# A change to a kernel

A Trainium2 kernel in raw Bass. Each change is traced through the code before it is run; then its result is given, and at the end why.

## The inputs

From the reference program:

~~~python
D_MODEL = 1024
BATCH = 1
SEQ = 1024
DEPTH = 2
DEC_BATCH = 8
DEC_SEQ = 1
PAST_LEN = 2048
PAGE_SIZE = 128
N_MIXERS = 2
HEAD_DIM = 64
RWKV_HEADS = D_MODEL // HEAD_DIM
DECAY_LORA = 64
AAA_LORA = 64
GATE_LORA = 128
N_MIX_VEC = 6
ATT_HEADS = D_MODEL // HEAD_DIM
KV_HEADS = 4
GROUP = ATT_HEADS // KV_HEADS
WINDOW = 128
ATT_BLOCK = 128
ROPE_DIM = HEAD_DIM // 4
ROPE_THETA = 500000.0
D_FF = 4 * D_MODEL
N_RWKV = (DEPTH + N_MIXERS - 1) // N_MIXERS
N_ATTN = DEPTH // N_MIXERS
NORM_EPS = 1e-6
LNX_EPS = 64e-5
N_ADA = 6
kernel_name = 'rwkv7_swa_sink_hybrid_decode_step'
~~~

The reference program's inputs, by name, type and shape:

~~~text
x_prompt: float32 [1, 1024, 1024]
x_sample: float32 [8, 1, 1024]
c_prompt: float32 [1, 1024]
c_sample: float32 [8, 1024]
state_wkv: float32 [1, 8, 16, 64, 64]
state_shift: float32 [1, 8, 1024]
cache_k: float32 [1, 8, 128, 4, 64]
cache_v: float32 [1, 8, 128, 4, 64]
norm1_g: float32 [2, 1024]
norm2_g: float32 [2, 1024]
ada_w: float32 [2, 1024, 6144]
ada_b: float32 [2, 6144]
mlp_up: float32 [2, 1024, 4096]
mlp_down: float32 [2, 4096, 1024]
final_g: float32 [1024]
rw_mix: float32 [1, 6, 1024]
rw_wr: float32 [1, 1024, 1024]
rw_wk: float32 [1, 1024, 1024]
rw_wv: float32 [1, 1024, 1024]
rw_wo: float32 [1, 1024, 1024]
rw_w0: float32 [1, 1024]
rw_w1: float32 [1, 1024, 64]
rw_w2: float32 [1, 64, 1024]
rw_a0: float32 [1, 1024]
rw_a1: float32 [1, 1024, 64]
rw_a2: float32 [1, 64, 1024]
rw_g1: float32 [1, 1024, 128]
rw_g2: float32 [1, 128, 1024]
rw_kk: float32 [1, 1024]
rw_ka: float32 [1, 1024]
rw_rk: float32 [1, 16, 64]
rw_lnx_g: float32 [1, 1024]
rw_lnx_b: float32 [1, 1024]
at_wqkv: float32 [1, 1024, 1536]
at_bqkv: float32 [1, 1536]
at_wo: float32 [1, 1024, 1024]
at_sink: float32 [1, 16]
~~~

## The kernel

This version passes the check below. Parts that the changes do not touch are left out, as marked.

~~~python
from contextlib import ExitStack, contextmanager
import numpy as np
import concourse.bass as bass
from concourse import mybir
F32 = mybir.dt.float32
F32R = mybir.dt.float32r
ALU = mybir.AluOpType
ACT = mybir.ActivationFunctionType
AX = mybir.AxisListType.X
D = 1024
DB = D // 128
SEQ = 1024
DEC = 8
NV = 1 + DEC
TOK = SEQ + DEC
NT = 3
TT = TOK // NT
HD = 64
# ... lines 19 to 24 stand in the diff
WIN = 128
EPS = 1e-6
LNX_EPS = 64e-5
DECAY_SCALE = float(np.exp(-0.5))
SCALE = HD ** -0.5
# ... lines 30 to 34 left out
PARAM_AT = {}
# ... lines 36 to 38 left out
        PARAM_AT[_name] = _at
# ... lines 40 to 76 left out
class Chain:
    def __init__(self, eng, sem, per=0, i=0, base=0):
        self.eng, self.sem, self.n = eng, sem, 0
        self.start = i * per + base
        self.per = per
    def link(self, ins):
        ins.then_inc(self.sem, 1)
        self.n += 1
        self.eng.wait_ge(self.sem, self.start + self.n)
class Net:
    def semaphore(self, name):
# ... lines 88 to 91 left out
    net.sems = []
# ... lines 93 to 97 left out
def blk(ap, i):
    return ap[:, bass.ds(i, 1), :].rearrange("p a n -> p (a n)")
def build(nc, io):
    with ExitStack() as root:
        net = Net()
        net.nc, net.io = nc, io
        def sb(name, shape, dt=F32):
            return root.enter_context(nc.sbuf_tensor(name, shape, dt))
        net.const = sb("const", [128, CONST_N])
        net.param = sb("param", [128, 3 * 128])
        net.mod = sb("mod", [128, 2 * N_ADA * DB, NV])
        net.csil = sb("c_silu", [128, DB, 32])
        net.gain = sb("gain", [128, 5, DB, NV])
        def scratch(name, shape):
            return nc.dram_tensor(name, shape, F32).ap()
        net.scratch = scratch
        net.x_saved = scratch("x_saved", [128, DB, TOK])
        net.hx_saved = scratch("hx_saved", [128, DB, 1 + TOK])
        net.sL, net.sLm, net.sA, net.sG, net.sRt, net.sAt, net.sBt, net.sKt, net.sBS, net.sBV = (
            scratch("scr_" + n, [DB, 128, TOK]) for n in ("L", "Lm", "A", "G", "Rt", "At", "Bt", "Kt", "BS", "BV"))
# ... lines 118 to 124 stand in the diff
            net.pend = rwkv.enter_context(nc.sbuf_tensor("pend", [128, DB, NCH], F32))
            net.Ps = rwkv.enter_context(nc.sbuf_tensor("Ps", [128, DB, DEC], F32))
            with ExitStack() as mixed:
                net.hx = mixed.enter_context(nc.sbuf_tensor("hx", [128, DB, 1 + TOK], F32))
                with ExitStack() as first:
                    net.X = first.enter_context(nc.sbuf_tensor("X0", [128, DB, TOK], F32))
# ... lines 131 to 147 left out
        net.X = sb("X", [128, DB, TOK])
# ... lines 149 to 154 left out
        with ExitStack() as ops:
            operands(net, ops, "at", False)
            with ExitStack() as heads:
                def hb(name, shape):
                    return heads.enter_context(nc.sbuf_tensor(name, shape, F32))
# ... lines 160 to 177 left out
def operands(net, ctx, tag, with_weights=True):
    nc = net.nc
    net.HH = ctx.enter_context(nc.sbuf_tensor(f"{tag}_HH", [128, DB, TOK], F32R))
    net.HL = ctx.enter_context(nc.sbuf_tensor(f"{tag}_HL", [128, DB, TOK], F32R))
# ... lines 182 to 185 left out
    net.wraw = ctx.enter_context(nc.sbuf_tensor(f"{tag}_wraw", [128, 2, DB, 128], F32))
    net.wH = ctx.enter_context(nc.sbuf_tensor(f"{tag}_wH", [128, 2, DB, 128], F32R))
    net.wL = ctx.enter_context(nc.sbuf_tensor(f"{tag}_wL", [128, 2, DB, 128], F32R))
# ... lines 189 to 191 left out
class Ada:
# ... lines 193 to 197 left out
        self.net = net
        sem = lambda name: net.semaphore(f"{tag}_{name}")
# ... lines 200 to 205 left out
    def load(self, sp, g, layer, column):
        for k in range(DB):
            sp.wait_ge(self.s_used, g * DB + k + 1)
            w = self.net.io["ada_w"][bass.ds(layer, 1), k * 128:(k + 1) * 128, bass.ds(column, self.GROUP)]
            sp.dma_start(self.ring[:, k % self.SLOTS, :], w.rearrange("a p n -> p (a n)")).then_inc(self.s_w[k % self.SLOTS], 16)
# ... lines 211 to 220 left out
    def turn(self, pe, g):
        pe.wait_ge(self.s_strip, g + 2)
        pe.wait_ge(self.s_mod, g + 1)
        for r in range(4):
            ins = pe.transpose(self.accT[:, r, :], self.strip[:, r * 128:(r + 1) * 128], c_(self.net, "ident"))
        ins.then_inc(self.s_accT, 1)
# ... lines 227 to 238 left out
def make_gain(dve, net, slot, done):
    layer = slot // 2
    scale = mod_part(net, layer, (1, 4)[slot % 2])
# ... lines 242 to 244 left out
def stage_start(net):
    nc, io = net.nc, net.io
    with ExitStack() as ctx:
        def sb(name, shape, dt=F32):
            return ctx.enter_context(nc.sbuf_tensor(name, shape, dt))
        def sem(name):
            return net.semaphore(name)
        rows = sb("param_rows", [128, 3, 128])
# ... lines 253 to 258 left out
        tp = [ctx.enter_context(nc.psum_tensor(f"tp{i}", [128, 4, 128], F32)) for i in range(2)]
        s_const, s_param, s_c, s_x = sem("s_const"), sem("s_param"), sem("s_c"), sem("s_x")
# ... lines 261 to 263 left out
        s_dv = sem("s_dv")
        ident = c_(net, "ident")
# ... lines 266 to 355 left out
class Norm:
    def __init__(self, net, ctx, tag, gain, shift, keep=None, split=True, sq=None, rs=None, ps=None):
        nc = net.nc
        self.net, self.gain, self.shift, self.keep, self.split = net, gain, shift, keep, split
        sem = lambda name: net.semaphore(f"{tag}_{name}")
        self.sq = ctx.enter_context(nc.sbuf_tensor(f"{tag}_sq", [128, 2, TOK], F32)) if sq is None else sq
        self.rs = ctx.enter_context(nc.sbuf_tensor(f"{tag}_rs", [128, TOK], F32)) if rs is None else rs
        self.ps = ctx.enter_context(nc.psum_tensor(f"{tag}_ps", [128, NT, 512], F32)) if ps is None else ps
        self.s_sq, self.s_used, self.s_sum = sem("sq"), sem("sq_used"), sem("sum")
        self.s_mean, self.s_root, self.s_rs = sem("mean"), sem("root"), sem("rs")
        self.s_xn, self.s_h, self.s_hi, self.s_lo = sem("xn"), sem("h"), sem("hi"), sem("lo")
        self.s_smp, self.s_dv = sem("smp"), sem("dv")
    def pe(self, pe):
        ones = c_(self.net, "ones")
        for b in range(DB):
            pe.wait_ge(self.s_sq, b + 1)
            for n in range(NT):
                ins = pe.matmul(self.ps[:, n, 0:TT], ones, self.sq[:, b % 2, n * TT:(n + 1) * TT], start=(b == 0), stop=(b == DB - 1))
            ins.then_inc(self.s_used, 1)
    def act(self, act):
        net = self.net
# ... lines 377 to 394 left out
        net = self.net
# ... lines 396 to 418 left out
    def low(self, dve, b):
        net = self.net
        dve.wait_ge(self.s_hi, b + 1)
        dve.wait_ge(self.s_h, b + 1)
        dve.tensor_tensor(net.HL[:, b, :], self.h(b)[:, 0:TOK], net.HH[:, b, :].bitcast(F32), ALU.subtract).then_inc(self.s_lo, 1)
class Panels:
    LOW0, DONE0 = 2, 2 * NT
    def __init__(self, net, ctx, tag, cols=128):
        nc = net.nc
        self.net, self.cols = net, cols
        sem = lambda name: net.semaphore(f"{tag}_{name}")
        self.acc = ctx.enter_context(nc.psum_tensor(f"{tag}_acc", [128, NT, 512], F32))
        self.landed = [sem("landed0"), sem("landed1")]
        self.high, self.low = sem("high"), sem("low")
        self.done, self.free = sem("acc_done"), sem("acc_free")
    def load(self, sp, p, s, src, cols=None):
        sp.wait_ge(self.low, p + 1)
        sp.dma_start(self.net.wraw[:, s, :, 0:cols or self.cols], src).then_inc(self.landed[s], 16)
    def split(self, pool, p, s, i, cols=None):
        net = self.net
# ... lines 439 to 446 left out
    def multiply(self, pe, p, s, hi, lo, ready=None, free=None):
        net = self.net
# ... lines 449 to 462 left out
    def multiply_by_block(self, pe, p, s, cols, lo, used, before=None):
        net = self.net
# ... lines 465 to 483 left out
    X = blk(net.X, m)
# ... lines 485 to 487 left out
        ins = dve.scalar_tensor_tensor(out=X[:, a:z], in0=pan.acc[:, n, 0:z - a], scalar=blk(gate, m)[:, 0:1], in1=X[:, a:z], op0=ALU.mult, op1=ALU.add)
# ... lines 489 to 499 left out
        def sb(name, shape, dt=F32):
            return ctx.enter_context(nc.sbuf_tensor(f"mlp{layer}_{name}", shape, dt))
        def sem(name):
            return net.semaphore(f"mlp{layer}_{name}")
# ... lines 504 to 506 left out
        smp = sb("smp", [128, DEC])
# ... lines 508 to 570 left out
def row(scratch, b):
    return scratch[bass.ds(b, 1)].rearrange("a p t -> p (a t)")
# ... lines 573 to 576 left out
        sem = lambda name: net.semaphore(f"rn_{name}")
# ... lines 578 to 580 left out
        s_in, s_tp, s_prev, s_last, s_out, s_zero = sem("in"), sem("tp"), sem("prev"), sem("last"), sem("out"), sem("zero")
        ident = c_(net, "ident")
# ... lines 583 to 621 left out
    def __init__(self, net, ctx, tag, which, buf=None, hx=None):
        self.net, self.at, self.hx = net, PARAM_AT["rw_mix"] + 8 * which, hx
        sem = lambda name: net.semaphore(f"{tag}_{name}")
        self.buf = ctx.enter_context(net.nc.sbuf_tensor(f"{tag}_xm", [128, 2, TOK], F32)) if buf is None else buf
        self.s_hx = [sem("hx0"), sem("hx1")] if hx is not None else None
        self.s_d, self.s_xm, self.s_hi, self.s_lo = sem("d"), sem("xm"), sem("hi"), sem("lo")
    def load(self, act, b):
        act.dma_start(self.hx[:, b % 2, :], self.net.hx_saved[:, b]).then_inc(self.s_hx[b % 2], 16)
# ... lines 630 to 639 left out
        net = self.net
        def low(b):
            dve.wait_ge(self.s_hi, b + 1)
            dve.tensor_tensor(net.HL[:, b, :], self.buf[:, b % 2, :], net.HH[:, b, :].bitcast(F32), ALU.subtract).then_inc(self.s_lo, 1)
# ... lines 644 to 659 left out
        self.net, self.which = net, which
        sem = lambda name: net.semaphore(f"{tag}_{name}")
        self.buf = ctx.enter_context(net.nc.sbuf_tensor(f"{tag}_xm", [128, 2, TOK], F32))
        self.s_d, self.s_xm, self.s_hi, self.s_lo, self.s_used = sem("d"), sem("xm"), sem("hi"), sem("lo"), sem("used")
# ... lines 664 to 675 left out
        net = self.net
# ... lines 677 to 690 left out
        def sb(name, shape, dt=F32):
            return ctx.enter_context(nc.sbuf_tensor(f"lora_{name}", shape, dt))
        def sem(name):
            return net.semaphore(f"lora_{name}")
# ... lines 695 to 700 left out
        s_w2, s_in, s_ps, s_out, s_dv, s_ready = sem("w2"), sem("inner"), sem("ps"), sem("out"), sem("dv"), sem("ready")
# ... lines 702 to 791 left out
        def sb(name, shape, dt=F32):
            return ctx.enter_context(nc.sbuf_tensor(f"r_{name}", shape, dt))
        def sem(name):
            return net.semaphore(f"r_{name}")
# ... lines 796 to 852 left out
        def sb(name, shape, dt=F32):
            return ctx.enter_context(nc.sbuf_tensor(f"k_{name}", shape, dt))
        def sem(name):
            return net.semaphore(f"k_{name}")
# ... lines 857 to 859 left out
        k, sq, inv, am, bq, bs = (sb(n, [128, TOK]) for n in ("k", "sq", "inv", "am", "bq", "bs"))
# ... lines 861 to 866 left out
        s_sq, s_exp, s_ln, s_inv, s_bsev = sem("sq"), sem("exp"), sem("ln"), sem("inv"), sem("bsev")
        s_m, s_out, s_bq, s_dv = sem("max"), sem("out"), sem("bonus"), sem("dv")
# ... lines 869 to 878 left out
            def body(b, s, i):
                pan.load(sp, b, s, panel_of(w, b * 128))
                sp.wait_ge(s_out, b + 1)
                sp.wait_ge(s_M, b + 1)
                sp.wait_ge(s_st[s], i * 48 + 48)
                for buf, src in ((A, net.sA), (L, net.sL), (Lm, net.sLm), (Rt, net.sRt)):
                    sp.dma_start(buf[:, s, :], row(src, b)).then_inc(s_ld[s], 16)
# ... lines 886 to 908 left out
            def squares(b):
                pe.wait_ge(s_bsev, b + 1)
                for n in range(NT):
                    pe.wait_ge(s_sq, b * NT + n + 1)
                    ins = pe.matmul(ps[:, n, 0:TT], headsum, sq[:, n * TT:(n + 1) * TT], start=True, stop=True)
                ins.then_inc(s_ss, 1)
# ... lines 915 to 1033 left out
def stage_v(net):
    nc, io = net.nc, net.io
    with ExitStack() as ctx:
        def sb(name, shape, dt=F32):
            return ctx.enter_context(nc.sbuf_tensor(f"v_{name}", shape, dt))
        def sem(name):
            return net.semaphore(f"v_{name}")
# ... lines 1041 to 1045 left out
        tb = [ctx.enter_context(nc.psum_tensor(f"v_tb{i}", [128, 4, 128], F32)) for i in range(3)]
        s_bs, s_v, s_bv, s_bvst = [sem("bs0"), sem("bs1")], sem("v"), sem("bv"), [sem("bvst0"), sem("bvst1")]
        s_t, s_tev, s_vst, s_M, s_z, s_diag, s_zst = sem("t"), sem("tev"), sem("vst"), sem("M"), sem("z"), sem("diag"), sem("zst")
# ... lines 1049 to 1053 left out
        ident = c_(net, "ident")
# ... lines 1055 to 1060 left out
            def body(b, s, i, ada_from=None):
                sp.wait_ge(s_bvst[s], i * 16 + 16)
                sp.dma_start(bs[:, s, :], row(net.sBS, b)).then_inc(s_bs[s], 16)
                if not (isinstance(b, int) and b == DB - 1):
                    pan.load(sp, b + 1, 1 - s, panel_of(w, b * 128 + 128))
                if ada_from:
                    ada.load(sp, b - A0, *ada_from)
# ... lines 1068 to 1088 left out
            def body(b, s, i):
                pan.split(pool, b, s, i)
                if not (isinstance(b, int) and b == 0):
                    product(b - 1, 1 - s, i + s - 1)
# ... lines 1093 to 1095 left out
        def _(pe):
            def turn(b, s):
# ... lines 1098 to 1106 left out
            def body(b, s, with_ada=False):
                pan.multiply(pe, b, s, net.HH, net.HL, ready=(mix.s_lo, 1))
                if with_ada:
                    ada.multiply(pe, b - A0)
                if not (isinstance(b, int) and b == 0):
                    turn(b - 1, 1 - s)
                if with_ada:
                    ada.turn(pe, b - A0)
# ... lines 1115 to 1207 left out
class Samples:
    ROWS = HD // NCH
    LINKS = 9
    def __init__(self, net, ctx):
        nc = net.nc
        self.net = net
        def sb(name, shape):
            return ctx.enter_context(nc.sbuf_tensor(f"step_{name}", shape, F32))
        sem = lambda name: net.semaphore(f"step_{name}")
        self.cols = sb("cols", [128, 4, DB, DEC])
        self.rows = sb("rows", [DEC, 5, D])
# ... lines 1219 to 1222 left out
        self.s_in, self.s_S, self.s_t, self.s_tev = sem("in"), sem("S"), sem("t"), sem("tev")
        self.s_rows, self.s_vec, self.s_dv, self.s_out = sem("rows"), sem("vec"), sem("dv"), sem("out")
    def load(self, sp):
        net = self.net
        for i, src in enumerate((net.sAt, net.sRt, net.sBt, net.sKt)):
            sp.dma_start(self.cols[:, i], src[:, :, SEQ:TOK].rearrange("b p t -> p b t")).then_inc(self.s_in, 16)
        sp.dma_start(self.S[:], net.io["state_wkv"][0].rearrange("s h i j -> (s h) i j")).then_inc(self.s_S, 16)
        sp.dma_start(self.vec[:, 5, :], net.sV[SEQ:TOK].rearrange("s (h d) -> (s h) d", d=HD)).then_inc(self.s_vec, 16)
    def turn(self, pe, banks):
        pe.wait_ge(self.s_in, 64)
        for n in range(10):
            i, h = n // 2, n % 2
            if n >= 2:
                pe.wait_ge(self.s_tev, n - 1)
# ... lines 1237 to 1239 left out
            ins.then_inc(self.s_t, 1)
        pe.wait_ge(self.s_tev, 10)
    def spread(self, act, banks):
        for n in range(10):
            act.wait_ge(self.s_t, n + 1)
            act.activation(self.rows[:, n // 2, (n % 2) * 512:(n % 2) * 512 + 512].rearrange("s (q c) -> s q c", q=4), banks[n % 2][0:DEC], ACT.Copy).then_inc(self.s_tev, 1)
        act.wait_ge(self.s_tev, 10)
        act.dma_start(self.net.sSmp.rearrange("i s c -> s i c"), self.rows[:]).then_inc(self.s_rows, 16)
        act.wait_ge(self.s_rows, 16)
        for i in range(5):
            act.dma_start(self.vec[:, i, :], self.net.sSmp[i].rearrange("s (h d) -> (s h) d", d=HD)).then_inc(self.s_vec, 16)
    def step(self, dve, c, part):
# ... lines 1252 to 1255 left out
        rows = bass.ds(c * self.ROWS, self.ROWS)
# ... lines 1257 to 1268 left out
        assert len(work) == self.LINKS
        reads_last = (0, 2, 3, 4, 5, 6, 7, 8)
        for n in range(3 * part, 3 * part + 3):
            if n in reads_last:
                dve.wait_ge(self.s_dv, c * self.LINKS + n + 1)
            work[n]().then_inc(self.s_dv, 1)
# ... lines 1275 to 1281 stand in the diff
    Q = DB // 2
    BODY = 4
    with ExitStack() as ctx:
        def sb(name, shape, dt=F32):
            return ctx.enter_context(nc.sbuf_tensor(f"c_{name}", shape, dt))
        def sem(name):
            return net.semaphore(f"c_{name}")
        ARI = sb("ARI", [128, 2, DB, 3, 2, C])
        BK = sb("BK", [128, 2, 2, 2, DB, 128])
        Z = sb("Z", [128, 2, 2, DB, C])
        V = sb("V", [128, 2, 2, DB, 128])
        G = sb("G", [128, 2, DB, 5, C])
# ... lines 1294 to 1300 stand in the diff
        smp = Samples(net, ctx)
        s_zero, s_zero2, s_ld = sem("zero"), sem("zero2"), [sem("ld0"), sem("ld1")]
# ... lines 1303 to 1308 stand in the diff
        lt_at, le_at = CONST_AT["lt"], CONST_AT["le"]
        maskK = net.const[:, lt_at:lt_at + 192].unsqueeze(1).unsqueeze(1).to_broadcast([128, 2, 2, 192])
        maskB = net.const[:, le_at:le_at + 128].unsqueeze(1).to_broadcast([128, 4, 128])
# ... lines 1312 to 1314 left out
        def chunks(eng, work):
            with eng.Fori(0, NCH // BODY - 1) as i:
                for k in range(BODY):
# ... lines 1318 to 1323 stand in the diff
            sp.wait_ge(s_zero, 4)
            sp.wait_ge(s_zero2, 2)
            with sp.Fori(0, NCH // BODY) as i:
                for s in range(2):
                    two = i * 2 + s
                    sp.wait_ge(s_Y, two * 2 + 1)
                    t = bass.ds(two * 2 * C, 2 * C)
                    for n, src in enumerate((net.sAt, net.sRt)):
                        sp.dma_start(ARI[:, s, :, n].rearrange("p b c t -> p b (c t)"), src[:, :, t].rearrange("b p t -> p b t")).then_inc(s_ld[s], 16)
                    for n, src in enumerate((net.sBt, net.sKt)):
                        for h in range(2):
                            r = slice(64 * h, 64 * h + 64)
                            for c in range(2):
                                sp.dma_start(BK[r, s, c, n, :, r], src[:, r, bass.ds(two * 2 * C + c * C, C)].rearrange("b p t -> p b t")).then_inc(s_ld[s], 16)
                    for c in range(2):
                        rows = net.sV[bass.ds(two * 2 * C + c * C, C)].rearrange("t (b h d) -> h t b d", h=2, d=HD)
                        for h in range(2):
                            r = slice(64 * h, 64 * h + 64)
                            sp.dma_start(V[r, s, c, :, r], rows[h]).then_inc(s_ld[s], 16)
                    sp.dma_start(Z[:, s].rearrange("p c b t -> p (c b) t"), net.sT[bass.ds(two * 2, 2)].rearrange("c b p t -> p (c b) t")).then_inc(s_ld[s], 16)
            smp.store(sp)
        @block.gpsimd
        def _(pool):
# ... lines 1347 to 1349 left out
            def work(c, k, i, last):
                s, cc = k // 2, k % 2
                decay = net.pend[:, :, bass.ds(c, 1)]
                pool.wait_ge(s_S, c + 1)
                pool.wait_ge(s_D, c + 1)
# ... lines 1355 to 1366 stand in the diff
                h = b % 2
                return pe.matmul(out[64 * h:64 * h + 64, b // 2, :], lhsT, rhs, start=start, stop=stop, skip_group_check=True, tile_position=(0, 64 * h))
# ... lines 1369 to 1379 left out
            def chunk(c, k, i, last):
                s, cc, g = k // 2, k % 2, k % 2
                pe.wait_ge(s_S, c + 1)
                pe.wait_ge(s_Ua, c + 1)
                pe.wait_ge(s_Ud, c + 1)
# ... lines 1385 to 1393 left out
                pe.wait_ge(s_Ua, c + 2)
                pe.wait_ge(s_Ud, c + 2)
# ... lines 1396 to 1398 left out
                pe.wait_ge(s_Yev, c + 1)
# ... lines 1400 to 1403 left out
                pe.wait_ge(s_Sa, c + 2)
                pe.wait_ge(s_Sd, c + 2)
                for b in range(DB):
                    ins = mm(pD, b, G[:, g, b, 1, :], SA[:, b, :], False, True)
                ins.then_inc(s_D, 1)
                for b in range(DB):
                    mm(pY, b, G[:, g, b, 3, :], V[:, s, cc, b, :], False, False)
                    ins = mm(pY, b, G[:, g, b, 0, :], SA[:, b, :], False, True)
# ... lines 1412 to 1421 stand in the diff
                for q in range(4):
                    ins = pe.transpose(pT[:, q, :], S[:, 4 * n + q, :], ident)
# ... lines 1424 to 1427 left out
                yield out[r, h::2, r], src[64 * h:64 * h + 64, :, r]
        @block.scalar
# ... lines 1430 to 1455 stand in the diff
            act.wait_ge(s_Tev, 3)
# ... lines 1457 to 1464 stand in the diff
            for buf in (BK[:, 0], U[:], SA[:], S[:]):
                dve.memset(buf, 0.0).then_inc(s_zero, 1)
# ... lines 1467 to 1480 stand in the diff
                dve.tensor_tensor(G[:, g, b, 0:2].rearrange("p b i t -> p b (i t)"), pB[:], maskB, ALU.mult).then_inc(s_Gev, 1)
                dve.tensor_tensor(G[:, g, b, 2:5].rearrange("p (q b) i t -> p q b (i t)", q=2), pK[:, :, 0:384].rearrange("p q (b x) -> p q b x", b=2), maskK, ALU.mult).then_inc(s_Gev, 1)
            def work(c, k, i, last):
# ... lines 1484 to 1487 left out
                ins.then_inc(s_Ud, 1)
                if not last:
# ... lines 1490 to 1500 stand in the diff
                    for (o, p), (d, _) in zip(halves(h, S, pD), halves(h, Sd, pD)):
                        ins = dve.tensor_tensor(o, p, d, ALU.add)
                ins.then_inc(s_S, 1)
# ... lines 1504 to 1514 stand in the diff
        self.pan = Panels(net, ctx, tag)
        self.smp = ctx.enter_context(net.nc.sbuf_tensor(f"{tag}_smp", [128, DEC], F32))
        self.s_smp = net.semaphore(f"{tag}_smp")
    def sp(self, sp):
        with sp.Fori(0, DB // 2) as j:
            for s in range(2):
                self.load(sp, j, s)
    def load(self, sp, j, s):
        self.pan.load(sp, j * 2 + s, s, panel_of(self.w, j * 256 + s * 128))
# ... lines 1524 to 1527 left out
    def pe(self, pe, ready=None):
        with pe.Fori(0, DB // 2) as j:
            for s in range(2):
                self.pan.multiply(pe, j * 2 + s, s, self.net.HH, self.net.HL, ready=ready)
    def dve_start(self, dve):
        dve.sem_inc(self.pan.low, self.pan.LOW0)
        dve.sem_inc(self.pan.done, self.pan.DONE0)
        dve.sem_inc(self.pan.free, NT)
    def dve(self, dve):
        with dve.Fori(0, DB // 2) as j:
            for s in range(2):
                m = j * 2 + s
                add_gated(dve, self.net, self.pan, m, m, self.gate, self.smp[:], self.pan.free, self.s_smp, m)
def stage_rwkv_out(net):
    nc, io = net.nc, net.io
    with ExitStack() as ctx:
        def sb(name, shape, dt=F32):
            return ctx.enter_context(nc.sbuf_tensor(f"o_{name}", shape, dt))
# ... lines 1546 to 1582 stand in the diff
        @block.gpsimd
        def _(pool):
# ... lines 1585 to 1655 stand in the diff
    nc, io = net.nc, net.io
    with ExitStack() as ctx:
        def sb(name, shape, dt=F32):
            return ctx.enter_context(nc.sbuf_tensor(f"q_{name}", shape, dt))
        def sem(name):
            return net.semaphore(f"q_{name}")
# ... lines 1662 to 1666 left out
        ps = ctx.enter_context(nc.psum_tensor("q_ps", [128, NT, 512], F32))
        norm = Norm(net, ctx, "qn", net.gain[:, 2], mod_part(net, 1, 0), sq=kv, rs=cos, ps=ps)
        tb = [ctx.enter_context(nc.psum_tensor(f"q_tb{i}", [128, 4, 128], F32)) for i in range(2)]
        s_ang, s_x, s_t, s_tev, s_sw, s_rot, s_dv, s_kd = sem("ang"), sem("x"), sem("t"), sem("tev"), sem("sw"), sem("rot"), sem("dv"), sem("kd")
        s_vd = sem("vd")
        ident, swap = c_(net, "ident"), c_(net, "swap")
# ... lines 1673 to 1678 left out
        def _(sp):
            for p in range(2):
                pan.load(sp, p, p, panel_of(w, v_at + p * 128))
            sp.wait_ge(norm.s_lo, DB)
# ... lines 1683 to 1695 left out
        def _(pe):
            def turn(v):
# ... lines 1698 to 1718 left out
            def body(b, s, i):
                pan.multiply(pe, b + 4, s, net.HH, net.HL)
                if isinstance(b, int) and b == 0:
                    partners(3, kv[:, 1, :])
                else:
                    partners(b + 3, blk(net.Q, b - 1))
# ... lines 1725 to 1785 left out
def stage_attend_samples(net):
    nc, io = net.nc, net.io
    with ExitStack() as ctx:
        def sb(name, shape, dt=F32):
            return ctx.enter_context(nc.sbuf_tensor(f"as_{name}", shape, dt))
        def sem(name):
            return net.semaphore(f"as_{name}")
# ... lines 1793 to 1795 left out
        ST, PT = sb("ST", [WIN, 128]), sb("PT", [WIN, 128])
        R = sb("R", [128, WIN + 1])
# ... lines 1798 to 1801 left out
        tb = [ctx.enter_context(nc.psum_tensor(f"as_tb{i}", [128, 4, 128], F32)) for i in range(2)]
        pST, pR, pB, pO, pK, pKs = (ctx.enter_context(nc.psum_tensor(f"as_p{i}", [128, 512], F32)) for i in range(6))
        s_ck, s_cv, s_sink, s_zero, s_out = sem("ck"), sem("cv"), sem("sink"), sem("zero"), sem("out")
        s_t, s_tev, s_q, s_ST, s_STev, s_R, s_dv = sem("t"), sem("tev"), sem("q"), sem("ST"), sem("STev"), sem("R"), sem("dv")
        s_e, s_P, s_PT, s_PTev, s_O, s_k, s_kev = sem("e"), sem("P"), sem("PT"), sem("PTev"), sem("O"), sem("k"), sem("kev")
        s_hi = sem("hi")
        ident, ones = c_(net, "ident"), c_(net, "ones")
# ... lines 1809 to 1826 left out
        def _(pe):
# ... lines 1828 to 1835 left out
            def turn(s):
                if s >= 2:
                    pe.wait_ge(s_tev, s - 1)
                for k in range(KV):
                    ins = pe.transpose(tb[s % 2][:, k, :], ck[:, s, k].rearrange("w a d -> w (a d)"), ident)
                ins.then_inc(s_t, 1)
# ... lines 1842 to 1925 left out
    TILES = SEQ // 128
    with ExitStack() as ctx:
        def sb(name, shape, dt=F32):
            return ctx.enter_context(nc.sbuf_tensor(f"at_{name}", shape, dt))
        def sem(name):
            return net.semaphore(f"at_{name}")
# ... lines 1932 to 1937 left out
        pT = ctx.enter_context(nc.psum_tensor("at_pT", [128, 4, 2, 128], F32))
        pO = [ctx.enter_context(nc.psum_tensor(f"at_pO{i}", [128, 2, 128], F32, )) for i in range(2)]
        s_qs, s_vs, s_zero = sem("qs"), sem("vs"), sem("zero")
        s_in, s_s, s_sev, s_nm, s_e, s_P = sem("in"), sem("s"), sem("sev"), sem("nm"), sem("e"), sem("P")
        s_t, s_tev, s_o, s_hi, s_lo, s_dv, s_dv2 = sem("t"), sem("tev"), sem("o"), sem("hi"), sem("lo"), sem("dv"), sem("dv2")
        ident = c_(net, "ident")
# ... lines 1944 to 1995 left out
            def turn(t, k):
                n, first = keys(t)
                pe.wait_ge(s_P, t * KV + k + 1)
                pe.wait_ge(s_tev, t * KV + k + 1)
                for g in range(4):
                    for j in range(n):
                        ins = pe.transpose(pT[:, g, j, :], S[:, k % 2, g, j * 128:(j + 1) * 128], ident)
                ins.then_inc(s_t, 1)
# ... lines 2004 to 2034 left out
            def turned(t, k):
                n, first = keys(t)
                act.wait_ge(s_t, t * KV + k + 1)
                act.wait_ge(s_o, t * KV + k + 1)
                act.activation(PT[:, :, 0:n, :], pT[:, :, 0:n, :], ACT.Copy).then_inc(s_tev, 1)
# ... lines 2040 to 2085 left out
            def low(t, k):
                dve.wait_ge(s_hi, t * KV + k + 1)
                o = lambda x: x[:, 2 * k:2 * k + 2, bass.ds(t * 128, 128)]
                dve.tensor_tensor(o(net.HL), pO[k % 2][:], o(net.HH).bitcast(F32), ALU.subtract).then_inc(s_lo, 1)
# ... lines 2090 to 2104 left out
        proj = Project(net, ctx, "aop", io["at_wo"][0], mod_part(net, 1, 2))
# ... lines 2106 to 2117 left out
        rows = ctx.enter_context(nc.sbuf_tensor("f_rows", [128, 2, D], F32))
        zero = ctx.enter_context(nc.sbuf_tensor("f_zero", [128, DB, NV], F32))
        norm = Norm(net, ctx, "fn", net.gain[:, 4], zero[:], keep=y, split=False)
        tb = [ctx.enter_context(nc.psum_tensor(f"f_tb{i}", [128, 4, 128], F32)) for i in range(4)]
        s_zero, s_t, s_tev, s_out = net.semaphore("f_zero"), net.semaphore("f_t"), net.semaphore("f_tev"), [net.semaphore("f_out0"), net.semaphore("f_out1")]
        ident = c_(net, "ident")
        TILES = SEQ // 128
        block = ctx.enter_context(nc.Block())
        def over_tiles(eng, body):
            with eng.Fori(0, TILES // 2) as i:
                for s in range(2):
                    body(i * 2 + s, s, i, 128)
            body(TILES, 0, TILES // 2, DEC)
# ... lines 2131 to 2146 left out
            def turn(t, s, i, n):
                for h in range(2):
                    pe.wait_ge(s_tev, t * 2 + h + 1)
                    for q in range(4):
                        ins = pe.transpose(tb[2 * s + h][0:n, q, :], y[:, 4 * h + q, t * 128:t * 128 + n], ident)
                    ins.then_inc(s_t, 1)
# ... lines 2153 to 2158 left out
            def body(t, s, i, n):
                act.wait_ge(s_out[s], i * 16 + 16)
                for h in range(2):
                    act.wait_ge(s_t, t * 2 + h + 1)
                    act.activation(rows[0:n, s, h * 512:(h + 1) * 512].rearrange("p (q c) -> p q c", q=4), tb[2 * s + h][0:n], ACT.Copy).then_inc(s_tev, 1)
# ... lines 2164 to 2192 left out
~~~

## The check

Each version is built for the chip and then run in the instruction-level simulator with its race detector on. The run must end, and the outputs must be finite and agree with the reference within bounds. A version can fail by a data race, a semaphore race, a deadlock, NaN or inf, wrong values, a read of memory that it has not written, or a refusal by the build. The simulator fills memory that was never written with NaN and refuses most reads of bytes that still belong to an earlier tile. The race detector takes semaphore waits and drains, with what follows from them, as order. Queue order serves between TensorE's matmuls and transposes, except in the row-tile case below; on another engine it does not order a compute instruction's write after an earlier compute instruction's read, whatever the distance. It also counts as data races, when nothing orders them, two engines on one PSUM bank and 32-partition quadrant, reads included; two matmuls from different row tiles of one tiling mode into one bank and quadrant; and two Pool instructions in which different Q7 cores both read or both write the same 16 partitions, the cores being counted from each operand's start partition. A wait on an engine's compute instruction covers its earlier compute instructions. Most reads of SBUF or PSUM bytes last written under another tensor's name are refused, padding included.

## Change 1, to the kernel above

~~~diff
--- before.py
+++ after.py
@@ -19,6 +19,8 @@
 HEADS = D // HD
 C = 64
 NCH = SEQ // C
+Y_LAG = 3
+Y_PAD = Y_LAG + 1
 N_ADA = 6
 FF_GROUPS = 4
 KV = 4
@@ -118,7 +120,8 @@
         net.sM = scratch("scr_M", [NCH, DB, 128, C])
         net.sT = scratch("scr_T", [NCH, DB, 128, C])
         net.sV = scratch("scr_V", [TOK, D])
-        net.sY = scratch("scr_Y", [TOK, D])
+        net.sY = scratch("scr_Y", [DEC, D])
+        net.sYc = scratch("scr_Yc", [DB, 128, Y_PAD * C + SEQ])
         net.sSmp = scratch("scr_Smp", [5, DEC, D])
         with ExitStack() as rwkv:
             net.sprev = rwkv.enter_context(nc.sbuf_tensor("sprev", [128, DB, DEC], F32))
@@ -1275,7 +1278,7 @@
     def store(self, sp):
         sp.wait_ge(self.s_dv, NCH * self.LINKS + 1)
         sp.dma_start(self.net.io["out_wkv_sample"][0].rearrange("s h i j -> (s h) i j"), self.S[:]).then_inc(self.s_out, 16)
-        sp.dma_start(self.net.sY[SEQ:TOK].rearrange("s (h d) -> (s h) d", d=HD), self.y[:]).then_inc(self.s_out, 16)
+        sp.dma_start(self.net.sY.rearrange("s (h d) -> (s h) d", d=HD), self.y[:]).then_inc(self.s_out, 16)
         sp.wait_ge(self.s_out, 32)
 def stage_scan(net):
     nc, io = net.nc, net.io
@@ -1294,7 +1297,10 @@
         S, U, SA = sb("S", [128, DB, 128]), sb("U", [128, DB, 128]), sb("SA", [128, DB, 128])
         Sd = sb("Sd", [128, DB, 128])
         eye = sb("eye", [128, C])
-        Y = sb("Y", [128, 2, Q, 128])
+        Y = sb("Y", [128, BODY, Q, 128])
+        ysq = sb("ysq", [128, Q * 2, HD])
+        ym, yv = sb("ym", [128, Q * 2]), sb("yv", [128, Q * 2])
+        Yt = sb("Yt", [128, 2, DB, 2, C])
         St = sb("St", [128, DB, 128])
         pU, pSA, pD, pY, pB, pT = (ctx.enter_context(nc.psum_tensor(f"c_p{n}", [128, Q, 128], F32)) for n in ("U", "A", "D", "Y", "B", "T"))
         pK = ctx.enter_context(nc.psum_tensor("c_pK", [128, 2, 512], F32))
@@ -1303,6 +1309,8 @@
         s_U, s_SA, s_D, s_Y, s_G, s_Gev = sem("U"), sem("SA"), sem("D"), sem("Y"), sem("G"), sem("Gev")
         s_Ua, s_Ud, s_Sa, s_Sd, s_S = sem("Ua"), sem("Ud"), sem("Sa"), sem("Sd"), sem("S")
         s_dec, s_dS, s_eye = sem("dec"), sem("dS"), sem("eye")
+        s_ym, s_yc, s_ysq, s_yv, s_yr, s_yi, s_yn = sem("ym"), sem("yc"), sem("ysq"), sem("yv"), sem("yr"), sem("yi"), sem("yn")
+        s_yT, s_yTe, s_ydv, s_yz = sem("yT"), sem("yTe"), sem("ydv"), sem("yz")
         s_Yev, s_yst = sem("Yev"), [sem("yst0"), sem("yst1")]
         s_T, s_Tev, s_out = sem("T"), sem("Tev"), sem("out")
         ident = c_(net, "ident")
@@ -1318,6 +1326,8 @@
                     work(i * BODY + k, k, i, False)
             for k in range(BODY):
                 work(NCH - BODY + k, k, NCH // BODY - 1, k == BODY - 1)
+        heads = lambda y: y.rearrange("p q (a d) -> p (q a) d", a=2)
+        each = lambda x: x.unsqueeze(2).to_broadcast([128, Q * 2, HD])
         @block.sync
         def _(sp):
             smp.load(sp)
@@ -1355,12 +1365,22 @@
                 if not last:
                     diagonal(c + 1, (k + 1) % BODY)
                 pool.tensor_tensor(Sd[:], S[:], decay.to_broadcast([128, DB, 128]), ALU.mult).then_inc(s_dS, 1)
+                normalise(c, k)
+            def normalise(c, k):
+                y = heads(Y[:, (k - 1) % BODY])
+                pool.wait_ge(s_ym, c + 1)
+                pool.tensor_tensor(y, y, each(ym[:]), ALU.subtract).then_inc(s_yc, 1)
+                y = heads(Y[:, (k - 2) % BODY])
+                pool.wait_ge(s_yi, c + 1)
+                pool.tensor_tensor(y, y, each(yv[:]), ALU.mult).then_inc(s_yn, 1)
             def diagonal(c, k):
                 pool.wait_ge(s_Y, c + 1)
                 pool.tensor_tensor(ARI[:, k // 2, :, 2, k % 2, :], eye[:].unsqueeze(1).to_broadcast([128, DB, C]),
                                    net.pend[:, :, bass.ds(c, 1)].to_broadcast([128, DB, C]), ALU.mult).then_inc(s_dec, 1)
             diagonal(0, 0)
             chunks(pool, work)
+            for k in range(Y_LAG):
+                normalise(NCH + k, k)
         @block.tensor
         def _(pe):
             def mm(out, b, lhsT, rhs, start, stop):
@@ -1412,10 +1432,21 @@
                 ins.then_inc(s_Y, 1)
                 if not last:
                     grams(*ahead, 1)
+                turn(c, k)
+            def turn(c, k):
+                pe.wait_ge(s_yn, c + 1)
+                pe.wait_ge(s_yTe, c + 1)
+                for q in range(Q):
+                    ins = pe.transpose(pT[:, q, :], Y[:, (k - Y_LAG) % BODY, q, :], ident)
+                ins.then_inc(s_yT, 1)
             smp.turn(pe, (pT, pY))
             for half in range(2):
                 grams(0, 0, 0, half)
+            pe.wait_ge(s_yz, 1)
             chunks(pe, chunk)
+            for k in range(Y_LAG):
+                turn(NCH + k, k)
+            pe.wait_ge(s_yTe, NCH + Y_LAG + 1)
             pe.wait_ge(s_S, NCH + 1)
             for n in range(2):
                 pe.wait_ge(s_Tev, n + 1)
@@ -1430,26 +1461,40 @@
         def _(act):
             smp.spread(act, (pT, pY))
             def work(c, k, i, last):
-                s = k % 2
                 act.wait_ge(s_U, c + 1)
                 for o, p in halves(0, U, pU):
                     ins = act.activation(o, p, ACT.Copy)
                 ins.then_inc(s_Ua, 1)
+                turned(c, k, i)
                 act.wait_ge(s_SA, c + 1)
                 for o, p in halves(0, SA, pSA):
                     ins = act.activation(o, p, ACT.Copy)
                 ins.then_inc(s_Sa, 1)
+                squares(c, k)
                 act.wait_ge(s_Y, c + 1 + Y0)
-                if k < 2:
-                    act.wait_ge(s_yst[s], i * 64 + 32)
-                else:
-                    act.wait_ge(s_yst[s], i * 64 + 64)
-                act.activation(Y[:, s], pY[:], ACT.Copy).then_inc(s_Yev, 1)
-                act.wait_ge(s_Yev, c + 2)
-                rows = net.sY[bass.ds(c * C, C)].rearrange("t (q h d) -> h t q d", h=2, d=128)
-                for h in range(2):
-                    act.dma_start(rows[h], Y[64 * h:64 * h + 64, s]).then_inc(s_yst[s], 16)
+                act.activation(Y[:, k], pY[:], ACT.Copy).then_inc(s_Yev, 1)
+            def turned(c, k, i):
+                e = (k - Y_LAG) % BODY
+                slot, place = e // 2, e % 2
+                act.wait_ge(s_yT, c + 1)
+                if k == 1:
+                    act.wait_ge(s_yst[1], i * 16 + 16)
+                elif k == 3:
+                    act.wait_ge(s_yst[0], i * 16 + 16)
+                act.activation(Yt[:, slot, :, place, :].rearrange("p (q h) t -> p q h t", h=2), pT[:].rearrange("p q (h t) -> p q h t", h=2), ACT.Copy).then_inc(s_yTe, 1)
+                if place == 1:
+                    act.wait_ge(s_yTe, c + 2)
+                    act.dma_start(net.sYc[:, :, bass.ds(c * C, 2 * C)].rearrange("b p t -> p b t"), Yt[:, slot].rearrange("p b c t -> p b (c t)")).then_inc(s_yst[slot], 16)
+            def squares(c, k):
+                act.wait_ge(s_yc, c + 2)
+                act.wait_ge(s_yv, c + 1)
+                act.activation(ysq[:], heads(Y[:, (k - 1) % BODY]), ACT.Square).then_inc(s_ysq, 1)
+                act.activation(yv[:], yv[:], ACT.Sqrt).then_inc(s_yr, 1)
+            act.wait_ge(s_yz, 1)
             chunks(act, work)
+            for k in range(Y_LAG):
+                turned(NCH + k, k, NCH // BODY)
+                squares(NCH + k, k)
             for n in range(2):
                 act.wait_ge(s_T, n + 1)
                 act.activation(St[:, 4 * n:4 * n + 4, :], pT[:], ACT.Copy).then_inc(s_Tev, 1)
@@ -1457,8 +1502,8 @@
             for h in range(2):
                 r = slice(64 * h, 64 * h + 64)
                 act.dma_start(io["out_wkv_prompt"][0, 0].rearrange("(b h) i j -> h i b j", h=2)[h], St[r, :, r]).then_inc(s_out, 16)
-            for s in range(2):
-                act.wait_ge(s_yst[s], NCH // 2 * 32 + 32)
+            act.wait_ge(s_yst[0], (NCH // BODY + 1) * 16)
+            act.wait_ge(s_yst[1], (NCH // BODY + 1) * 16 + 16)
             act.wait_ge(s_out, 32)
         @block.vector
         def _(dve):
@@ -1467,14 +1512,17 @@
             for h in range(2):
                 r = slice(64 * h, 64 * h + 64)
                 dve.tensor_copy(eye[r], ident[r, r]).then_inc(s_eye, 1)
+            for n, buf in enumerate((Y, ysq, Yt)):
+                dve.memset(buf[:], 0.0).then_inc(s_ydv, 1)
+            dve.wait_ge(s_ydv, 3)
+            dve.sem_inc(s_yz, 1)
             dve.wait_ge(s_zero, 4)
             dve.sem_inc(s_S, 1)
             dve.sem_inc(s_Y, Y0)
             dve.sem_inc(s_Gev, 2)
-            for x in (smp.s_dv, s_Yev, s_Ua, s_Ud, s_Sa, s_Sd, s_Tev, s_D):
+            dve.sem_inc(s_yst[1], 16)
+            for x in (s_yc, s_ysq, s_yn, s_yTe, smp.s_dv, s_Yev, s_Ua, s_Ud, s_Sa, s_Sd, s_Tev, s_D):
                 dve.sem_inc(x, 1)
-            for s in range(2):
-                dve.sem_inc(s_yst[s], 32)
             def masked(c, g, half):
                 dve.wait_ge(s_G, c * 2 + half + 1)
                 b = slice(4 * half, 4 * half + 4)
@@ -1490,11 +1538,13 @@
                     dve.wait_ge(s_Y, c + Y0)
                     masked(c + 1, 1 - g, 0)
                 smp.step(dve, c, 0)
+                mean(c, k, c)
                 dve.wait_ge(s_SA, c + 1)
                 for o, p in halves(1, SA, pSA):
                     ins = dve.tensor_copy(o, p)
                 ins.then_inc(s_Sd, 1)
                 smp.step(dve, c, 1)
+                variance(c)
                 dve.wait_ge(s_D, c + 2)
                 dve.wait_ge(s_dS, c + 1)
                 for h in range(2):
@@ -1504,11 +1554,31 @@
                 if not last:
                     masked(c + 1, 1 - g, 1)
                 smp.step(dve, c, 2)
+                inverse(c)
+            def mean(c, k, made):
+                dve.wait_ge(s_Yev, made + 1)
+                dve.wait_ge(s_yc, c + 1)
+                dve.tensor_reduce(ym[:], heads(Y[:, (k - 1) % BODY]), AX, ALU.add).then_inc(s_ydv, 1)
+                dve.wait_ge(s_ydv, 3 + c * 2 + 1)
+                dve.tensor_scalar(ym[:], ym[:], 1.0 / HD, None, ALU.mult).then_inc(s_ym, 1)
+            def variance(c):
+                dve.wait_ge(s_ysq, c + 1)
+                dve.wait_ge(s_yn, c + 1)
+                dve.tensor_reduce(yv[:], ysq[:], AX, ALU.add).then_inc(s_ydv, 1)
+                dve.wait_ge(s_ydv, 3 + c * 2 + 2)
+                dve.tensor_scalar(yv[:], yv[:], 1.0 / HD, LNX_EPS, ALU.mult, ALU.add).then_inc(s_yv, 1)
+            def inverse(c):
+                dve.wait_ge(s_yr, c + 1)
+                dve.reciprocal(yv[:], yv[:]).then_inc(s_yi, 1)
             for half in range(2):
                 masked(0, 0, half)
             dve.wait_ge(smp.s_S, 16)
             dve.wait_ge(smp.s_vec, 96)
             chunks(dve, work)
+            for k in range(Y_LAG):
+                mean(NCH + k, k, NCH)
+                variance(NCH + k)
+                inverse(NCH + k)
 class Project:
     def __init__(self, net, ctx, tag, w, gate):
         self.net, self.w, self.gate = net, w, gate
@@ -1546,37 +1616,32 @@
         def sem(name):
             return net.semaphore(f"o_{name}")
         proj = Project(net, ctx, "op", io["rw_wo"][0], mod_part(net, 0, 2))
-        rows, sq = sb("rows", [128, 2, D]), sb("sq", [128, D])
-        mean, var = sb("mean", [128, HEADS]), sb("var", [128, HEADS])
-        yc = sb("yc", [128, DB, TOK])
-        bv, g = sb("bv", [128, 2, TOK]), sb("g", [128, 2, TOK])
-        tb = [ctx.enter_context(nc.psum_tensor(f"o_tb{i}", [128, 4, 128], F32)) for i in range(4)]
-        s_x, s_y, s_root, s_n, s_t, s_tev = sem("x"), [sem("y0"), sem("y1")], sem("root"), sem("n"), sem("t"), sem("tev")
+        rows, sq = sb("rows", [DEC, D]), sb("sq", [DEC, D])
+        mean, var = sb("mean", [DEC, HEADS]), sb("var", [DEC, HEADS])
+        smp = sb("smp", [128, DB, DEC])
+        y, bv, g = (sb(n, [128, 2, TOK]) for n in ("y", "bv", "g"))
+        tb = ctx.enter_context(nc.psum_tensor("o_tb", [128, 2, 4, 128], F32))
+        s_x, s_y, s_root, s_n, s_t, s_tev = sem("x"), sem("y"), sem("root"), sem("n"), sem("t"), sem("tev")
         s_var, s_dv = sem("var"), sem("dv")
-        s_bg, s_aff, s_u, s_hi, s_lo = [sem("bg0"), sem("bg1")], sem("aff"), sem("u"), sem("hi"), sem("lo")
+        s_bg, s_in, s_aff, s_u, s_hi, s_lo = [sem("bg0"), sem("bg1")], sem("in"), sem("aff"), sem("u"), sem("hi"), sem("lo")
         ident = c_(net, "ident")
-        TILES = SEQ // 128
-        LINKS = 7
         block = ctx.enter_context(nc.Block())
-        def over_tiles(eng, body):
-            with eng.Fori(0, TILES // 2) as i:
-                for s in range(2):
-                    body(i * 2 + s, s, i, 128)
-            body(TILES, 0, TILES // 2, DEC)
         @block.sync
         def _(sp):
-            def load(t, s, i, n):
-                sp.wait_ge(s_t, t * 2 + 2)
-                sp.dma_start(rows[0:n, s, :], net.sY[bass.ds(t * 128, n)]).then_inc(s_y[s], 16)
-            over_tiles(sp, load)
-            sp.dma_start(net.X[:], net.x_saved).then_inc(s_x, 16)
+            def load(b):
+                s = b % 2
+                if b >= 2:
+                    sp.wait_ge(s_lo, b - 1)
+                sp.dma_start(y[:, s, 0:SEQ], net.sYc[b][:, Y_PAD * C:Y_PAD * C + SEQ]).then_inc(s_bg[s], 16)
+                sp.dma_start(bv[:, s, :], net.sBV[b]).then_inc(s_bg[s], 16)
+                sp.dma_start(g[:, s, :], net.sG[b]).then_inc(s_bg[s], 16)
+            sp.dma_start(rows[:], net.sY).then_inc(s_y, 16)
+            load(0)
             for s in range(2):
                 proj.load(sp, 0, s)
-            with sp.Fori(0, DB // 2) as j:
-                for s in range(2):
-                    sp.wait_ge(s_lo, j * 2 + s + 1)
-                    sp.dma_start(bv[:, s, :], row(net.sBV, j * 2 + s)).then_inc(s_bg[s], 16)
-                    sp.dma_start(g[:, s, :], row(net.sG, j * 2 + s)).then_inc(s_bg[s], 16)
+            for b in range(1, DB):
+                load(b)
+            sp.dma_start(net.X[:], net.x_saved).then_inc(s_x, 16)
             with sp.Fori(1, DB // 2) as j:
                 for s in range(2):
                     proj.load(sp, j, s)
@@ -1585,71 +1650,64 @@
             proj.pool(pool)
         @block.tensor
         def _(pe):
-            pe.sem_inc(s_t, 4)
-            def turn(t, s, i, n):
-                pe.wait_ge(s_n, t + 1)
-                pe.wait_ge(s_tev, t * 2 + 1)
-                pe.wait_ge(s_tev, t * 2 + 2)
-                for h in range(2):
-                    for q in range(4):
-                        b = 4 * h + q
-                        ins = pe.transpose(tb[2 * s + h][:, q, 0:n], rows[0:n, s, b * 128:(b + 1) * 128], ident[0:n, 0:n])
-                    ins.then_inc(s_t, 1)
-            over_tiles(pe, turn)
-            proj.pe(pe, ready=(s_lo, 3))
+            pe.wait_ge(s_n, 1)
+            for b in range(DB):
+                ins = pe.transpose(tb[:, b // 4, b % 4, 0:DEC], rows[:, b * 128:(b + 1) * 128], ident[0:DEC, 0:DEC])
+            ins.then_inc(s_t, 1)
+            proj.pe(pe, ready=(s_lo, 1))
         @block.scalar
         def _(act):
-            act.sem_inc(s_tev, 4)
-            def body(t, s, i, n):
-                act.wait_ge(s_var, t + 1)
-                act.activation(var[0:n], var[0:n], ACT.Sqrt).then_inc(s_root, 1)
-                for h in range(2):
-                    act.wait_ge(s_t, t * 2 + h + 5)
-                    act.activation(yc[:, 4 * h:4 * h + 4, bass.ds(t * 128, n)], tb[2 * s + h][:, :, 0:n], ACT.Copy).then_inc(s_tev, 1)
-            over_tiles(act, body)
-            act.wait_ge(s_tev, 4 + 2 * (TILES + 1))
-            with act.Fori(0, DB) as b:
-                y = blk(yc, b)
-                gain, shift = (net.param[:, bass.ds(b + PARAM_AT[n], 1)] for n in ("rw_lnx_g", "rw_lnx_b"))
-                act.activation(y, y, ACT.Identity, bias=shift, scale=gain).then_inc(s_aff, 1)
-            with act.Fori(0, DB) as b:
+            act.wait_ge(s_var, 1)
+            act.activation(var[:], var[:], ACT.Sqrt).then_inc(s_root, 1)
+            act.wait_ge(s_t, 1)
+            act.activation(smp[:].rearrange("p (h q) v -> p h q v", h=2), tb[:, :, :, 0:DEC], ACT.Copy).then_inc(s_tev, 1)
+            def affine(b):
+                x = y[:, b % 2, :]
+                gain, shift = (net.param[:, PARAM_AT[n] + b:PARAM_AT[n] + b + 1] for n in ("rw_lnx_g", "rw_lnx_b"))
+                act.wait_ge(s_in, b + 1)
+                act.activation(x, x, ACT.Identity, bias=shift, scale=gain).then_inc(s_aff, 1)
+            affine(0)
+            for b in range(DB):
+                if b + 1 < DB:
+                    affine(b + 1)
                 act.wait_ge(s_u, b * 2 + 2)
-                act.activation(blk(net.HH, b), blk(yc, b), ACT.Copy).then_inc(s_hi, 1)
+                act.activation(net.HH[:, b, :], y[:, b % 2, :], ACT.Copy).then_inc(s_hi, 1)
         @block.vector
         def _(dve):
             proj.dve_start(dve)
-            dve.sem_inc(s_lo, 2)
-            def body(t, s, i, n):
-                ch = Chain(dve, s_dv, LINKS, t)
-                y = rows[0:n, s, :].rearrange("p (h d) -> p h d", d=HD)
-                q = sq[0:n].rearrange("p (h d) -> p h d", d=HD)
-                m, v = mean[0:n], var[0:n]
-                bc = lambda x: x.unsqueeze(2).to_broadcast([n, HEADS, HD])
-                dve.wait_ge(s_y[s], i * 16 + 16)
-                ch.link(dve.tensor_reduce(m, y, AX, ALU.add))
-                ch.link(dve.tensor_scalar(m, m, 1.0 / HD, None, ALU.mult))
-                ch.link(dve.tensor_tensor(y, y, bc(m), ALU.subtract))
-                ch.link(dve.tensor_tensor(q, y, y, ALU.mult))
-                ch.link(dve.tensor_reduce(v, q, AX, ALU.add))
-                dve.tensor_scalar(v, v, 1.0 / HD, LNX_EPS, ALU.mult, ALU.add).then_inc(s_var, 1)
-                dve.wait_ge(s_root, t + 1)
-                ch.link(dve.reciprocal(v, v))
-                ch.link(dve.tensor_tensor(y, y, bc(v), ALU.mult))
-                dve.sem_inc(s_n, 1)
-                assert ch.n == LINKS
-            over_tiles(dve, body)
-            with dve.Fori(0, DB // 2) as j:
-                for s in range(2):
-                    b = j * 2 + s
-                    y = blk(yc, b)
-                    dve.wait_ge(s_aff, b + 1)
-                    dve.wait_ge(s_bg[s], j * 32 + 32)
-                    dve.tensor_tensor(y, y, bv[:, s, :], ALU.add).then_inc(s_u, 1)
-                    dve.wait_ge(s_u, b * 2 + 1)
-                    dve.tensor_tensor(y, y, g[:, s, :], ALU.mult).then_inc(s_u, 1)
-                    dve.wait_ge(s_u, b * 2 + 2)
-                    dve.wait_ge(s_hi, b + 1)
-                    dve.tensor_tensor(blk(net.HL, b), y, blk(net.HH, b).bitcast(F32), ALU.subtract).then_inc(s_lo, 1)
+            ch = Chain(dve, s_dv)
+            x = rows[:].rearrange("p (h d) -> p h d", d=HD)
+            q = sq[:].rearrange("p (h d) -> p h d", d=HD)
+            each = lambda v: v.unsqueeze(2).to_broadcast([DEC, HEADS, HD])
+            dve.wait_ge(s_y, 16)
+            ch.link(dve.tensor_reduce(mean[:], x, AX, ALU.add))
+            ch.link(dve.tensor_scalar(mean[:], mean[:], 1.0 / HD, None, ALU.mult))
+            ch.link(dve.tensor_tensor(x, x, each(mean[:]), ALU.subtract))
+            ch.link(dve.tensor_tensor(q, x, x, ALU.mult))
+            ch.link(dve.tensor_reduce(var[:], q, AX, ALU.add))
+            dve.tensor_scalar(var[:], var[:], 1.0 / HD, LNX_EPS, ALU.mult, ALU.add).then_inc(s_var, 1)
+            dve.wait_ge(s_root, 1)
+            ch.link(dve.reciprocal(var[:], var[:]))
+            dve.tensor_tensor(x, x, each(var[:]), ALU.mult).then_inc(s_n, 1)
+            dve.wait_ge(s_tev, 1)
+            def samples(b):
+                dve.wait_ge(s_bg[b % 2], 48 * (b // 2 + 1))
+                dve.tensor_copy(y[:, b % 2, SEQ:TOK], smp[:, b, :]).then_inc(s_in, 1)
+            def low(b):
+                dve.wait_ge(s_hi, b + 1)
+                dve.tensor_tensor(net.HL[:, b, :], y[:, b % 2, :], net.HH[:, b, :].bitcast(F32), ALU.subtract).then_inc(s_lo, 1)
+            samples(0)
+            for b in range(DB):
+                x = y[:, b % 2, :]
+                dve.wait_ge(s_aff, b + 1)
+                dve.tensor_tensor(x, x, bv[:, b % 2, :], ALU.add).then_inc(s_u, 1)
+                if b:
+                    low(b - 1)
+                if b + 1 < DB:
+                    samples(b + 1)
+                dve.wait_ge(s_u, b * 2 + 1)
+                dve.tensor_tensor(x, x, g[:, b % 2, :], ALU.mult).then_inc(s_u, 1)
+            low(DB - 1)
             dve.wait_ge(s_x, 16)
             proj.dve(dve)
 def stage_qkv(net):
~~~

### Trace

**Step 1. The hunks, in order.**
- Constants `Y_LAG = 3`, `Y_PAD = 4`.
- DRAM: `sY` shrinks to [DEC, D]; `sYc` [DB, 128, 1280] is new. `Samples.store` writes all of `sY`.
- Scan buffers: `Y` goes from 2 to 4 slots; `ysq`, `ym`, `yv`, `Yt` are new.
- Semaphores: `s_ym, s_yc, s_ysq, s_yv, s_yr, s_yi, s_yn, s_yT, s_yTe, s_ydv, s_yz`.
- Pool: `normalise` after each `s_dS`, plus three tail calls.
- TensorE: `turn(c, k)` at the end of `chunk`, into `pT`, plus a tail.
- ScalarE: `turned` between the U and SA copies, `squares` after the SA copy, new `s_yst` counts.
- VectorE: three memsets, changed initial increments, `mean`, `variance`, `inverse`.
- Output stage: prompt normalisation removed, samples only; `y`, `bv`, `g` in two slots; loops unrolled.

**Step 2. Slot arithmetic of Y.** Chunk c is copied into `Y[:, k]`. `mean(c)` reads `(k - 1) % 4`, chunk c-1, and waits `s_Yev >= c + 1`; the count starts at 1, so c copies are covered. Pool subtracts on the same slot and multiplies slot `(k - 2) % 4`, chunk c-2. `turn(c)` reads `(k - 3) % 4`, chunk c-3. At c=0 those are slots 3, 2, 1, all zeroed by the memset before `s_yz`. The slots agree.

**Step 3. Does yv belong to the chunk it scales?** `variance(c)` waits `s_ysq >= c + 1`, initial 1, so it reads the squares made by `squares(c-1)`, which are of chunk c-2. `squares(c)` then takes the root, `inverse(c)` the reciprocal, and Pool multiplies chunk c-2. At c=0 `ysq` is zero, so yv = LNX_EPS and the reciprocal is finite. The overwrite of `ysq` waits `s_yv >= c + 1`; that of `yv` waits `s_yn >= c + 1`, initial 1; that of `ym` waits `s_yc >= c + 1`, initial 1. All three are closed.

**Step 4. VectorE self-waits.** `s_ydv` is 3 after the memsets, then gains two per chunk. `mean` waits 3+2c+1 and `variance` 3+2c+2. At c=0 these are 4 and 5, at c=18 they are 40 and 41. The counts match the increments.

**Step 5. Yt and its DMAs.** e = (k-3) % 4 gives 1, 2, 3, 0 for k = 0 to 3. The DMAs leave at k=0 (slot 0) and k=2 (slot 1), to columns c*64. At c=4 chunks 0 and 1 go to 256, which is `Y_PAD * C`; at c=18 chunks 14 and 15 go to 1152..1279, the end of the row. For slot 1, trip i waits 16i+16 with 16 initial and i DMAs before; tail i=4 waits 80. The final waits are 80 and 96, each with five DMAs. They match.

**Step 6. Can ScalarE reach the SA copy?** In `work(c)` the order is `ins.then_inc(s_Ua, 1)`, then `turned(c, k, i)`, then `act.wait_ge(s_SA, c + 1)`, the SA copy and `ins.then_inc(s_Sa, 1)`. `turned` opens with `act.wait_ge(s_yT, c + 1)`. At c=0 this asks for `s_yT >= 1`.

Who raises `s_yT`? The name is new, so every use is in the diff. The only increment is `ins.then_inc(s_yT, 1)` in `turn`. VectorE's initial list is `(s_yc, s_ysq, s_yn, s_yTe, smp.s_dv, s_Yev, s_Ua, s_Ud, s_Sa, s_Sd, s_Tev, s_D)`; `s_yT` is absent. It starts at 0.

**Step 7. When does TensorE run turn(0, 0)?** It stands after `ins.then_inc(s_Y, 1)` and `grams(*ahead, 1)`, the end of `chunk`. Earlier in the same chunk stands `pe.wait_ge(s_Sa, c + 2)`, at c=0 a wait for 2. `s_Sa` has 1 from VectorE's initial increment. The second comes only from ScalarE's SA copy of work(0).

So TensorE stands at `s_Sa >= 2` with the value 1, and ScalarE stands at `s_yT >= 1` with the value 0. Each needs the other to go past its wait. ScalarE's queue is strict FIFO and the wait is in its stream, so the SA copy cannot be issued ahead.

**Step 8. Is there a way out?** `turn` calls before `chunks(pe, chunk)`: none, only `smp.turn`, which raises the samples' own `s_t`. The tail turns come after all the chunks. The unprinted lines of `chunk` are unchanged by the diff and cannot contain the new `turn`. In `chunk(c)` the wait on `s_Sa, c + 2` guards matmuls that read `SA` of this chunk, so it belongs to work(c), not to work(c-1). The cycle holds in the first chunk on every schedule.

**Step 9. The rest of the ring.** VectorE in work(0) can do `mean(0)` and its half of SA, then `variance(0)`, whose `s_ysq >= 1` and `s_yn >= 1` are met by the initial increments. It then stops at `s_D >= 2`, since TensorE's `s_D` comes after the `s_Sa` wait. Pool stops in turn, at `s_D` or at `diagonal`'s `s_Y`. Nobody frees the pair.

**Step 10. Output stage.** `load(b)` waits `s_lo >= b - 1`, so `low(b-2)` has read the slot. `samples(b)` waits 48 per use of a slot, for three DMAs. VectorE issues `low(b-1)` before `samples(b+1)`, which lets load b+1 run. `ready=(s_lo, 1)` fits a count without an initial 2. No cycle appears there.

**Step 11. Space.** The scan grows by 4096 (Y) + 2048 + 64 + 8192 = 14400 bytes per partition. The total cannot be formed, because the constants and part of the samples' buffers are not printed. `Y`, `ysq` and `Yt` lie in SBUF, legal for Pool; the transposes go to PSUM `pT`, read by ScalarE.

**Step 12. Weighing.** The slots, the statistics and the DMA counts agree. The one fault is the place of `turned(c, k, i)` ahead of the SA copy, while its `turn` follows that copy's consumer. It is certain at c=0 and comes before any value reaches `sYc`. The forecast is a deadlock between ScalarE at `s_yT` and TensorE at `s_Sa`.

Verdict before the run: it deadlocks (chance of passing: 3 in 100).

### Result

The version deadlocked.

~~~text
DeadlockException: Deadlock detected!
simulate(): machine quiescent with 7 timeline(s) still parked — deadlock:
  Core 0: PE waits for ACT, ACT waits for PE.
  The program has branches, so an instruction said to be still to come may never run.
  Core 0: PE is stuck at I-5827 (EventSemaphore, just before kernel.py:1388): c_Sa (Sem120) is 1 and must be >= 2. ACT I-6677 (Activation, kernel.py:1471) would add 1, but comes 5 instructions after I-6666, where ACT is stuck; 7 more instructions would add to it.
  Core 0: ACT is stuck at I-6666 (Activation, kernel.py:1484): c_yT (Sem133) is 0 and must be >= 1. PE I-5869 (Matmult, kernel.py:1440) would add 1, but comes 38 instructions after I-5827, where PE is stuck; 10 more instructions would add to it.
  Core 0: SP is stuck at I-14137 (FusedRegOps, just before kernel.py:1342): c_Y (Sem115) is 3 and must be >= 5. PE I-5851 (Matmult, kernel.py:1388) would add 1, but comes 24 instructions after I-5827, where PE is stuck; 7 more instructions would add to it.
  Core 0: PL is stuck at I-5582 (TensorTensor, kernel.py:1375): c_yi (Sem131) is 0 and must be >= 1. DVE I-6991 (Reciprocal, kernel.py:1572) would add 1, but comes 15 instructions after I-6964, where DVE is stuck; 10 more instructions would add to it.
  Core 0: DVE is stuck at I-6964 (EventSemaphore, just before kernel.py:1552): c_D (Sem114) is 1 and must be >= 2. PE I-5835 (Matmult, kernel.py:1388) would add 1, but comes 8 instructions after I-5827, where PE is stuck; 7 more instructions would add to it.
~~~

## Trying a fix

Steps 6 and 7 found this: PE at `c_Sa` 1 of 2, ACT at `c_yT` 0 of 1. `turned(c, k, i)` must follow the SA copy; behind the Y copy it also leaves `squares` and `s_Yev` independent of the turn.

~~~diff
--- before.py
+++ after.py
@@ -1466,5 +1466,4 @@
                     ins = act.activation(o, p, ACT.Copy)
                 ins.then_inc(s_Ua, 1)
-                turned(c, k, i)
                 act.wait_ge(s_SA, c + 1)
                 for o, p in halves(0, SA, pSA):
@@ -1474,4 +1473,5 @@
                 act.wait_ge(s_Y, c + 1 + Y0)
                 act.activation(Y[:, k], pY[:], ACT.Copy).then_inc(s_Yev, 1)
+                turned(c, k, i)
             def turned(c, k, i):
                 e = (k - Y_LAG) % BODY
~~~

Apart from the left-out `grams` waits, the turn of chunk c now needs only ScalarE work issued before `turned(c)`, plus Pool's `normalise(c - 1)`, which rests on the trip before. Overwriting a slot of `Y` stays safe: its last reader, `turn(c - 1)`, was awaited by `turned(c - 1)`. The counts of `s_yT`, `s_yTe` and `s_yst` stay. The left-out `grams` waits and the output stage, which has not yet run, are the remaining risks; they look small. Chance of passing: 82 in 100.

The patched version passed the check.

The patched version passed in the simulator; it was not run on a chip. The patch cures the fault and keeps every wait and count. It gives up the place of `turned` between the U and SA copies. The words "needs only" in the forecast leave out VectorE: ahead of `turn(c, k)`, `chunk` also waits for VectorE's parts of the U and SA copies of the same chunk, through `s_Ud` and `s_Sd`. "must follow the SA copy" is too strong, since `turn(c, k)` could instead go ahead of `pe.wait_ge(s_Sa, c + 2)`; that place was not run.

## Why change 1 failed

The deciding rule shows in the message: an engine's stream does not go past its own unmet wait, and here each increment sits behind the other's wait. Before the change, ScalarE's waits on TensorE in `work`, `s_U`, `s_SA` and `s_Y`, came in the order in which TensorE raises them. A chip would hang too (not run): the debugging page of the Trainium skill lists an unsatisfiable set of semaphore waits as a cause of hangs.

The trace in hindsight. Steps 6 and 7 decided it, and the message confirms both values.

Step 9 is false where it says "Pool stops in turn, at `s_D` or at `diagonal`'s `s_Y`". Pool's first `s_D` wait is met by the initial 1, and `s_Y` is 3 against the 2 that `diagonal(1, 1)` needs. Pool stops in `normalise` at `s_yi`, 0 against 1, because `inverse(0)` follows VectorE's `s_D` wait.

The pass of the patched version settles, for the simulator, the slot and DMA counts of steps 2 to 5.

To carry over. When a helper with a wait is inserted into one engine's stream, find where in the other engine's stream the increment that meets the wait is issued, and check that nothing ahead of that increment waits, directly or through a third engine, for something the first engine issues after the helper.
